# A change to a kernel

A Trainium2 kernel in Tile. Each change is traced through the code before it is run; then its result is given, and at the end why.

## The inputs

From the reference program:

~~~python
D_MODEL = 1024
BATCH = 1
SEQ = 1024
DEPTH = 2
N_MIXERS = 2
EXPAND = 2
D_INNER = EXPAND * D_MODEL
A_CHUNK = 128
A_GROUPS = 8
A_GROUP_DIM = D_INNER // A_GROUPS
B_HEADDIM = 64
B_HEADS = D_INNER // B_HEADDIM
B_GROUPS = 8
B_HEADS_PER_GROUP = B_HEADS // B_GROUPS
B_STATE = 128
B_CONV = 4
B_CHUNK = 128
B_GN = B_GROUPS * B_STATE
B_CONV_DIM = D_INNER + 2 * B_GN
B_IN_DIM = D_INNER + B_CONV_DIM + B_HEADS
N_A_LAYERS = (DEPTH + 1) // N_MIXERS
N_B_LAYERS = DEPTH // N_MIXERS
NORM_EPS = 1e-6
LN_EPS = 1e-5
kernel_name = "hybrid_sgu_ssd_interleaved"
_drawn_inputs = setup_inputs
def setup_inputs(seed: int = 0) -> dict:
    key = jax.random.key(seed)
    ks = jax.random.split(key, 20)
    f32 = jnp.float32
    nA, nB = N_A_LAYERS, N_B_LAYERS
    x = jax.random.normal(ks[0], (BATCH, SEQ, D_MODEL), f32)
    norm_w = 1.0 + 0.02 * jax.random.normal(ks[1], (DEPTH, D_MODEL), f32)
    final_norm_w = 1.0 + 0.02 * jax.random.normal(ks[2], (D_MODEL,), f32)
    a_w_in = jax.random.normal(ks[3], (nA, D_MODEL, 3 * D_INNER), f32) * D_MODEL ** -0.5
    a_ln_w = 1.0 + 0.02 * jax.random.normal(ks[4], (nA, D_INNER), f32)
    a_ln_b = 0.02 * jax.random.normal(ks[5], (nA, D_INNER), f32)
    a_w_s = jax.random.normal(ks[6], (nA, A_GROUPS, A_CHUNK, A_CHUNK), f32) * A_CHUNK ** -0.5
    a_b_s = 1.0 + 0.1 * jax.random.normal(ks[7], (nA, A_GROUPS, A_CHUNK), f32)
    a_w_out = jax.random.normal(ks[8], (nA, D_INNER, D_MODEL), f32) * D_INNER ** -0.5
    b_w_in = jax.random.normal(ks[9], (nB, D_MODEL, B_IN_DIM), f32) * D_MODEL ** -0.5
    b_conv_w = jax.random.normal(ks[10], (nB, B_CONV, B_CONV_DIM), f32) * B_CONV ** -0.5
    b_conv_b = 0.02 * jax.random.normal(ks[11], (nB, B_CONV_DIM), f32)
    dt0 = jnp.exp(jax.random.uniform(ks[12], (nB, B_HEADS), f32, np.log(1e-3), np.log(1e-1)))
    b_dt_bias = dt0 + jnp.log(-jnp.expm1(-dt0))
    b_a_log = jnp.log(jax.random.uniform(ks[13], (nB, B_HEADS), f32, 1.0, 16.0))
    b_d_skip = 1.0 + 0.1 * jax.random.normal(ks[14], (nB, B_HEADS), f32)
    b_norm_w = 1.0 + 0.02 * jax.random.normal(ks[15], (nB, D_INNER), f32)
    b_w_out = jax.random.normal(ks[16], (nB, D_INNER, D_MODEL), f32) * D_INNER ** -0.5
    return {"x": x, "norm_w": norm_w, "final_norm_w": final_norm_w,
            "a_w_in": a_w_in, "a_ln_w": a_ln_w, "a_ln_b": a_ln_b, "a_w_s": a_w_s, "a_b_s": a_b_s,
            "a_w_out": a_w_out,
            "b_w_in": b_w_in, "b_conv_w": b_conv_w, "b_conv_b": b_conv_b, "b_dt_bias": b_dt_bias,
            "b_a_log": b_a_log, "b_d_skip": b_d_skip, "b_norm_w": b_norm_w, "b_w_out": b_w_out}
def setup_inputs(seed=0):
    import zlib
    import numpy as np
    out = dict(_drawn_inputs(seed))
    spreads = {}
    factors = {'final_norm_w': 2.783,
     'a_ln_w': 7.191,
     'a_ln_b': 6.761,
     'b_conv_b': 3.19,
     'b_norm_w': 4.342}
    for name, (base, spread) in spreads.items():
        noise = np.random.default_rng([zlib.crc32(name.encode()), seed]).standard_normal(out[name].shape)
        drawn = base * np.exp(spread * noise) if base else spread * noise
        out[name] = __import__('jax').numpy.asarray(drawn.astype(out[name].dtype))
    for name, factor in factors.items():
        out[name] = (out[name] * factor).astype(out[name].dtype)
    return out
~~~

## The kernel

This version passes the check below. Parts that the changes do not touch are left out, as marked.

~~~python
from contextlib import ExitStack, nullcontext
import concourse.bass as bass
import concourse.tile as tile
from concourse import mybir
from concourse.masks import make_identity
from concourse._compat import with_exitstack
F32 = mybir.dt.float32
F32R = mybir.dt.float32r
AF = mybir.ActivationFunctionType
ALU = mybir.AluOpType
PSUM = bass.MemoryType.PSUM
DRAM = bass.MemoryType.DRAM
P = 128
T = 1024
D = 1024
DI = 2048
NT = T // P
KD = D // P
KI = DI // P
G = 8
# ... lines 21 to 45 left out
):
# ... lines 47 to 50 left out
    b_w_in, b_w_out = b_w_in[0], b_w_out[0]
    cst = ctx.enter_context(tc.tile_pool(name="cst", bufs=1))
    sb = ctx.enter_context(tc.tile_pool(name="sb", bufs=1))
# ... lines 54 to 56 left out
    dr = ctx.enter_context(tc.tile_pool(name="dr", bufs=1, space=DRAM))
    def s8(shape, name, dt=F32):
        return sb.tile(shape, dt, name=name, tag="s8", bufs=16)
    def q4(shape, name):
        return sb.tile(shape, F32, name=name, tag="q4", bufs=6)
    def k2(shape, name, dt=F32):
        return sb.tile(shape, dt, name=name, tag="k2", bufs=3)
    def k1(shape, name):
        return sb.tile(shape, F32, name=name, tag="k1", bufs=3)
    def tiny(shape, name):
        return sb.tile(shape, F32, name=name, tag="tiny", bufs=8)
    def wr(shape, name="wr"):
        return sb.tile(shape, F32, name=name, tag="wr", bufs=4)
    def wh(shape):
        return sb.tile(shape, F32R, name="wh", tag="wh", bufs=3)
    def wl(shape):
        return sb.tile(shape, F32R, name="wl", tag="wl", bufs=3)
    def acc(name):
        return ps[0].tile([P, 512], F32, name=name, tag="acc", bufs=6)
    def acc2(name):
        return ps[0].tile([P, 2, 512], F32, name=name, tag="acc2", bufs=2)
    n_sm = [2]
    def sm(name):
        return ps[0].tile([P, 512], F32, name=name, tag="sm", bufs=n_sm[0])
# ... lines 81 to 84 left out
    def split(hi, lo, src, eng=None, sign=1.0):
# ... lines 86 to 89 left out
        return (eng or nc.vector).tensor_tensor(out=lo, in0=src, in1=hi.bitcast(F32), op=ALU.subtract)
    def load_raw(srcs, kt):
        raw = wr([P, kt, sum(s.shape[1] for s in srcs)])
# ... lines 93 to 98 left out
    def load_w(srcs, kt):
        raw = load_raw(srcs, kt)
        hi, lo = wh(raw.shape), wl(raw.shape)
        split(hi, lo, raw)
        return hi, lo
    def mm3(o, l, r, start, stop, more=False):
        kw = dict(skip_group_check=more)
        nc.tensor.matmul(out=o, lhsT=l[0], rhs=r[0], start=start, stop=False, **kw)
        nc.tensor.matmul(out=o, lhsT=l[0], rhs=r[1], start=False, stop=False, **kw)
        nc.tensor.matmul(out=o, lhsT=l[1], rhs=r[0], start=False, stop=stop, **kw)
# ... lines 109 to 121 left out
    def rsqrt(dst, src, scale, eps, n, rows=P):
# ... lines 123 to 130 left out
    nc.gpsimd.affine_select(out=mask, in_=ones, pattern=[[1, P]], compare_op=ALU.is_ge,
                            fill=0.0, base=0, channel_multiplier=-1)
# ... lines 133 to 139 left out
    class Block:
        def __init__(self, H, W, token_major, done, eng=nc.vector, cols=256):
# ... lines 142 to 144 left out
        def load(self, kh, j):
            self.b[kh, j] = load_raw(self.W(kh, j), 4)
# ... lines 147 to 156 left out
        def prep(self, n, lo=None):
            b, TT = self.b, self.eng.tensor_tensor
            if n in (4, 6):
                self.sums()
            if n == 4:
                TT(out=b[1, 0], in0=b[1, 0], in1=self.t2, op=ALU.subtract)
            if n == 7:
                TT(out=b[0, 1], in0=b[1, 1], in1=b[0, 1], op=ALU.subtract)
            src = {1: b[0, 0], 2: b[1, 0], 4: b[1, 0], 7: b[0, 1], 3: b[1, 1]}.get(n)
            if src is None:
                src = self.t1 if n == 5 else self.t2
            h_, l_ = wh([P, 4, self.cols]), wl([P, 4, self.cols])
            split(h_, l_, src, lo)
            self.Y[n] = (h_, l_)
# ... lines 171 to 225 left out
    def v_block(gp):
        def done(name, i, a, b):
# ... lines 228 to 239 left out
        def W(kh, j):
# ... lines 241 to 244 left out
    def head():
        blk = v_block(0)
        V, S, G = nc.vector, nc.scalar, nc.gpsimd
        TTv, TTg = V.tensor_tensor, G.tensor_tensor
        rows, F, TP, ss, rs = {}, {}, {}, {}, {}
# ... lines 250 to 282 left out
        def lo(name, t, src):
            h_, l_ = part(name, t)
# ... lines 285 to 287 left out
        def yhi(n, src, eng=S.copy):
            blk.Y[n] = (wh([P, 4, 256]), wl([P, 4, 256]))
            eng(out=blk.Y[n][0], in_=src)
        def ylo(n, src, eng=TTv):
            eng(out=blk.Y[n][1], in0=src, in1=blk.Y[n][0].bitcast(F32), op=ALU.subtract)
        def again(t):
            h_, l_ = part("A12", t)
# ... lines 295 to 301 left out
        def s4(t, eng=TTg):
# ... lines 303 to 313 left out
        for kh, j in ((0, 0), (1, 0), (0, 1), (1, 1)):
# ... lines 315 to 392 left out
        for kh, j in ((0, 0), (1, 0), (0, 1), (1, 1)):
# ... lines 394 to 422 left out
    bnw = lambda c, th: par[:, (160, 208)[th] + c:(161, 209)[th] + c]
    convb = lambda c: par[:, 176 + c:177 + c]
    for gp in range(G // 2):
# ... lines 426 to 429 left out
        if gp == 1:
            ws = q4([P, G, P], "ws")
            nc.sync.dma_start(out=ws, in_=a_w_s[0].rearrange("g t s -> t g s"))
            nc.gpsimd.affine_select(out=ws, in_=ws, pattern=[[0, G], [-1, P]], compare_op=ALU.is_ge,
                                    fill=0.0, base=0, channel_multiplier=1)
# ... lines 435 to 437 left out
            addb_d = dr.tile([P, G, 2, P], F32, name="addb_d")
            for h in range(2):
                tp = sm("tp")
# ... lines 441 to 445 left out
                tp = sm("tp")
                nc.tensor.matmul(out=tp, lhsT=ones, rhs=wc, start=True, stop=True)
                ab = q4([P, 4, 2, P], "ab")
# ... lines 449 to 460 left out
    for g in range(G):
        v = s8([P, NT, 256], "v")
# ... lines 463 to 470 left out
        y = s8([P, 2, T], "y")
        def done_zu(name, i, a, b):
# ... lines 473 to 475 left out
            if j == 0:
# ... lines 477 to 479 left out
                nc.scalar.activation(ym, a, AF.Silu)
# ... lines 481 to 483 left out
        Block(HS, lambda kh, j: [a_w_in[kh * 512:(kh + 1) * 512, j * DI + g * 256:j * DI + (g + 1) * 256]],
              False, done_zu).run(behind={6: normalize})
        for m in range(2):
            c = g * 2 + m
            for th in range(2):
                mx = sm("mx")
# ... lines 490 to 498 left out
        yd = dr.tile([P, 2, T], F32, name=f"y_d{g}")
        y_d.append(yd)
        nc.gpsimd.dma_start(out=yd, in_=y)
    class Out:
        ORDER = (1, 7, 2, 6, 4, 5, 3)
        def __init__(self, src, w, scale, res, accs, keep, ran):
# ... lines 505 to 511 stand in the diff
            return self.half(th, nb)[tt]
        def load_a(self, i, kh, c):
            if c % 2 == 0:
                self.A[i, kh, c // 2] = s8([P, 4, 512], "ya")
            raw = self.a(i, kh, c)
            g = 4 * kh + c
            src = self.src[g][:, :, i * 512:(i + 1) * 512]
# ... lines 519 to 525 stand in the diff
        def load_b(self, kh, nb, q):
            t = self.B[kh, nb, q] = s8([P, 4, 512], "wb")
            nc.sync.dma_start(out=t, in_=self.wv(kh, nb, q))
        def b12_plus(self, kh, q):
            t = self.B[0, 1, q]
            nc.scalar.mul(t, t, -1.0)
            nc.gpsimd.dma_start(out=t, in_=self.wv(kh, kh, q), accum_op=ALU.add)
        def a(self, i, kh, c):
            return self.A[i, kh, c // 2][:, 2 * (c % 2):2 * (c % 2) + 2, :]
        def b(self, kh, nb, c):
            return self.B[kh, nb, c // 2][:, 2 * (c % 2):2 * (c % 2) + 2, :]
        def prep(self, n, c):
            if (n, c) in self.ops:
                return
            self.fetch(n, c)
# ... lines 541 to 546 stand in the diff
            split(xh, xl, x, sign=-1.0 if n == 6 else 1.0)
# ... lines 548 to 553 stand in the diff
            elif n == 7:
                if c == 0:
                    self.b12_plus(1, 1)
                self.add(B(0, 0, c), y)
            elif n == 2:
                nc.scalar.mul(y, y, -1.0)
        def add(self, dst, src):
            nc.gpsimd.dma_start(out=dst, in_=src, accum_op=ALU.add)
# ... lines 562 to 567 stand in the diff
                self.add(A(0, 1, c), A(0, 0, c))
            elif n == 4:
                if c % 2 == 0:
                    self.b12_plus(0, c // 2)
                self.add(A(1, 0, c), A(1, 1, c))
        def fetch(self, n, c):
            need = {1: (("a", 0, 0), ("b", 0, 0), ("b", 0, 1)), 11: (("a", 0, 0), ("b", 0, 0)),
                    2: (("a", 0, 1), ("b", 1, 0)), 22: (("a", 1, 1),), 4: (("b12", 0, 1),),
                    5: (("b", 1, 1),)}.get(n, ())
            if n in ((4,) if self.scale is None else (1, 11)):
                need += ("a", 1, 0),
            for kind, i, k in need:
                at = kind, i, k, c if kind == "a" else c // 2
                if at not in self.had:
                    self.had.add(at)
                    (self.load_a if kind == "a" else self.load_b)(*at[1:])
        def product(self, n, hook=None):
            if n in (1, 2, 5):
                self.acc[n] = self.accs(n)
            if n == 4:
                t = s8([P, 4, 512], "u")
# ... lines 589 to 594 left out
            for c in range(4):
                self.prep(n, c)
                at = seq.index((n, c)) + 1
                if at < len(seq) and seq[at][0] in self.ran:
                    self.prep(*seq[at])
# ... lines 600 to 602 left out
                X, Y = self.ops.pop((n, c))
                for i in range(4):
                    for k in range(2):
                        mm3(o[i], [m[:, k, i * P:(i + 1) * P] for m in X], [m[:, k, :] for m in Y],
# ... lines 607 to 616 left out
                    yield
        def prep_last(self, c):
            if c % 2 == 0:
                self.Y3.append((s8([P, 4, 512], "yh", F32R), s8([P, 4, 512], "yl", F32R)))
            s_ = slice(2 * (c % 2), 2 * (c % 2) + 2)
            split(self.Y3[-1][0][:, s_], self.Y3[-1][1][:, s_], self.b(1, 1, c))
        def prep_unit(self, i, eng=None):
            h_, l_ = wh([P, 8, P]), wl([P, 8, P])
            for q in range(2):
                s_ = slice(4 * q, 4 * q + 4)
                split(h_[:, s_], l_[:, s_], self.A[0, 1, q][:, :, i * P:(i + 1) * P], eng)
            self.ops[3, i] = h_, l_
        def last_mm(self, i):
            o = self.acc[3] = self.acc[5]
            Yh, Yl = zip(*self.Y3)
            if (3, i) not in self.ops:
                self.prep_unit(i)
            X = self.ops.pop((3, i))
# ... lines 635 to 637 left out
        def post(self, n, i):
# ... lines 639 to 653 left out
            if n in (2, 4, 5, 3):
                th, nb = {2: (0, 0), 4: (1, 0), 5: (1, 1), 3: (0, 1)}[n]
                r = self.row(th, i, nb)
                self.soon(n, i, lambda: nc.vector.tensor_tensor(out=r, in0=a, in1=r, op=ALU.add))
                self.soon(n, i + 1, lambda: self.square(th, i, nb))
        def flush(self):
            while self.late:
                self.late.pop(0)()
        def soon(self, n, i, f):
            if i < 3 or n in (5, 3):
                f()
            else:
                self.late.append(f)
        def square(self, th, tt, nb):
# ... lines 668 to 671 left out
            nc.scalar.activation(junk, self.row(th, tt, nb), AF.Square, accum_out=ss[:, nb:nb + 1])
            if nb == 0:
# ... lines 674 to 684 left out
        def rstd_b(self, th, tt):
            ss = self.ss.pop((th, tt))
            rsqrt_b(ss[:, 3:4], ss[:, 2:3], self.guess.pop((th, tt)), 1)
            return ss[:, 3:4]
    h1_d = [dr.tile([P, D], F32, name=f"h1_d{t}") for t in range(NT)]
    ao = Out(y_d, a_w_out, None, lambda t, nb: xr[t][:, nb * 512:(nb + 1) * 512],
             lambda n: [f("ao") for f in {1: (acc, acc, acc, acc), 2: (acc, acc, sm, sm), 5: (sm, sm, acc, acc)}[n]],
             True, Out.ORDER)
    H2 = {}
    nwb = q4([P, D], "nwb")
    nc.sync.dma_start(out=nwb, in_=norm_w[1, :].partition_broadcast(P))
    f01_d = dr.tile([P, 4, 512], F32, name="f01_d")
    def store_h1(th, tt, nb):
        nc.scalar.dma_start(out=h1_d[th * 4 + tt][:, nb * 512:(nb + 1) * 512], in_=ao.row(th, tt, nb))
    def hook_a(n, c):
        if n == 7:
            ao.fetch(2, c), ao.fetch(22, c)
        elif n in (2, 6, 4):
            if n > 2:
                ao.fetch({6: 4, 4: 5}[n], c)
            ao.sums(n, c)
    for n in (1, 7, 2, 6, 4):
        for _ in ao.product(n, hook_a):
            pass
# ... lines 709 to 718 left out
    for f in range(2):
        nc.sync.dma_start(out=dsk[f * 64:(f + 1) * 64, :], in_=dskv[f].partition_broadcast(64))
    nA = hv[:, 2:3]
    nc.scalar.activation(nA, hv[:, 1:2], AF.Exp)
    nc.vector.tensor_scalar(nA, nA, -1.0, None, ALU.mult)
    c0 = DI + DI + 2048
# ... lines 725 to 731 stand in the diff
            if u is not None:
# ... lines 733 to 744 stand in the diff
        w1 = k2([P, 8, 64], "wdt", F32R)
        split(w1[:, :, 0:32], w1[:, :, 32:64], raw)
        nc.vector.tensor_tensor(out=raw[:, 4:8], in0=raw[:, 4:8], in1=raw[:, 0:4], op=ALU.subtract)
        w0 = sb.tile([P, 4, 64], F32R, name="wdt", tag="k1", bufs=3)
        split(w0[:, :, 0:32], w0[:, :, 32:64], raw[:, 4:8])
        return [w1[:, 0:4], w0], [w1[:, 0:4], w1[:, 4:8]]
    def dt_mm(th, w):
        pd = sm("pd")
        for kh in range(2):
            X = H2[(("S1", "A22"), ("A11", "A12"))[th][kh]]
# ... lines 755 to 759 left out
    def dt_post(th, pd):
        part = k2([32, 512], "part")
        nc.scalar.copy(out=part, in_=pd[32:64, :])
        nc.vector.tensor_tensor(out=part, in0=pd[0:32, :], in1=part, op=ALU.add)
        for j in range(2):
# ... lines 765 to 771 stand in the diff
        TTv, TTg = V.tensor_tensor, Gp.tensor_tensor
        blk = zb[0]
        nrm, F, TP, S3, st = {}, {}, {}, {}, {}
        def norm(th, tt, rs):
            row = nrm[th, tt] = q4([P, D], "nrm")
            for nb in (0, 1) if th else (1, 0):
                cl = slice(nb * 512, (nb + 1) * 512)
                V.scalar_tensor_tensor(row[:, cl], ao.row(th, tt, nb), rs, nwb[:, cl], ALU.mult, ALU.mult)
        def tr(th, tt):
            tp = [acc("tp") for _ in range(2)]
# ... lines 782 to 786 left out
        def part(name, tt):
            return [m[:, :, tt * P:(tt + 1) * P] for m in H2[name]]
        def hi(name, tt, src):
            S.copy(out=part(name, tt)[0], in_=src)
        def lo(name, tt, src):
            h_, l_ = part(name, tt)
            TTv(out=l_, in0=src, in1=h_.bitcast(F32), op=ALU.subtract)
        def first(tt):
            if tt == 0:
                H2.update(new_H(("A11", "A12")))
            if tt % 2 == 0:
                st["f"] = s8([P, 2, 2, 4, P], "f")
            F[1, tt] = st["f"][:, tt % 2]
# ... lines 800 to 803 left out
        def second(tt):
            if tt == 0:
                H2.update(new_H(("A22", "S1", "S2", "S3", "S4")))
# ... lines 807 to 827 left out
        def rs(tt):
            return ao.rstd_b(0, tt)
        for n, _ in enumerate(ao.product(5)):
# ... lines 831 to 834 left out
        for kh, j in ((0, 0), (1, 0), (0, 1), (1, 1)):
            blk.load(kh, j)
# ... lines 837 to 882 left out
        blk.eng = V
        blk.prep(4)
        blk.eng = Gp
# ... lines 886 to 911 left out
        for kh, j in ((0, 0), (1, 0), (0, 1), (1, 1)):
# ... lines 913 to 934 left out
    V = nc.vector
# ... lines 936 to 977 left out
        for i, src in enumerate((dt, dte, cs)):
# ... lines 979 to 983 left out
        tok_of.update(tok=tok, decb=decb)
# ... lines 985 to 990 left out
    def conv_ops(dst, src, ch, halo=None):
# ... lines 992 to 1000 left out
    def xbc_block(kind, gs):
        held, halos = {}, {}
# ... lines 1003 to 1006 left out
        def W(kh, j):
            return [b_w_in[kh * 512:(kh + 1) * 512, c:c + n] for c, n in cols(j)]
        def out(th, i, j, src, halo=None):
            if kind == "x":
                g, m, c = gs[j], i, cols(j)[0][0] + i * P
            else:
                g, m, c = gs[i], 2 + j, cols(j)[i][0]
            dst = k2([P, 512], "xc")
            for op in conv_ops(dst, src, (c - DI) // P, halo):
                op()
            nc.scalar.activation(dst, dst, AF.Silu)
            nc.scalar.dma_start(out=xbc_d[g][:, th, m, :], in_=dst)
        def done(name, i, a, u):
# ... lines 1020 to 1034 left out
        b.wide = True
        return b
    def rest_a21():
        raw = s8([P, 4, 512], "f01")
# ... lines 1039 to 1042 left out
    sts = [{} for _ in range(G)]
    queue = []
    def drain(n=1):
        for _ in range(min(n, len(queue))):
            for f in queue.pop(0):
                f()
    def projections():
        seq = [(g, kind) for g in plain for kind in ("x", "bc")]
        raw, W = {}, {}
# ... lines 1052 to 1054 left out
        def load(i, kh):
            if i < len(seq):
                c = cols(*seq[i])
                r = slice(kh * 512, (kh + 1) * 512)
                raw[i, kh] = load_raw([b_w_in[r, c[0]:c[0] + 256]] if seq[i][1] == "x" else
                                      [b_w_in[r, k:k + P] for k in c], 4)
        def prep(i, kh):
            if i < len(seq):
                W[i, kh] = wh([P, 4, 256]), wl([P, 4, 256])
                split(*W[i, kh], raw.pop((i, kh)), nc.gpsimd if i else V)
                load(i + 1, kh)
        def push(g, kind, m, a):
            if m == 0:
                sts[g][kind] = s8([P, 2, T], kind)
            ops = conv_ops(sts[g][kind][:, m, :], a.rearrange("p a b -> p (a b)"), (cols(g, kind)[m] - DI) // P)
            n = len(queue)
            ops = [[o] for o in ops]
            if queue:
                queue[-1] += ops.pop(0)
            queue.extend(ops)
            if m == 1:
                queue.append([lambda: nc.scalar.activation(sts[g][kind], sts[g][kind], AF.Silu)])
            return len(queue) - n
        for kh in range(2):
            load(0, kh)
        yield
        for kh in range(2):
            prep(0, kh)
        yield
        last = 0
        for i, (g, kind) in enumerate(seq):
            for m in range(2):
                drain(len(queue) - last)
                ab = acc2("ab")
                for kh in range(2):
                    for th in range(2):
                        for k in range(4):
                            mm3(ab[:, th, :], [w[:, k, m * P:(m + 1) * P] for w in W[i, kh]],
                                [h_[:, k, :] for h_ in H2[f"A{2 - th}{kh + 1}"]], kh == 0 and k == 0,
                                kh == 1 and k == 3)
                            if (kh, th, k) == (1, 1, 3):
                                last = push(g, kind, m, ab)
                            if k % 2:
                                yield
                    if (m, kh) == (0, 1):
                        prep(i + 1, 0)
                    elif (m, kh) == (1, 0):
                        prep(i + 1, 1)
    pj = projections()
    for gs in (SPILT[:2], SPILT[2:]):
        for g in gs:
            xbc_d[g] = dr.tile([P, 2, 4, 512], F32, name=f"xbc_d{g}")
        xbc_block("x", gs).run(unit=convolve)
        if gs[0]:
            zb[3].eng = nc.gpsimd
            zb[3].run(unit=convolve, lo=nc.gpsimd)
        xbc_block("bc", gs).run(behind={6: rest_a21, 5: lambda: next(pj)} if gs[0] else {},
                                unit=convolve)
    next(pj)
    while len(todo) > LEFT:
        convolve()
    new_psum("ps_b")
# ... lines 1117 to 1135 stand in the diff
    def prefetch(g, th):
        st = sts[g]
        if g in xbc_d:
# ... lines 1139 to 1146 stand in the diff
                    out=ze[f * 64:(f + 1) * 64, 2 + pt].rearrange("p (c l) -> p c l", c=4),
                    in_=ecs_d[4 * th:4 * th + 4, 4 * g + 2 * pt + f, :].partition_broadcast(64))
    class Scan:
# ... lines 1150 to 1166 stand in the diff
            src = cs_d[c, 4 * self.g:4 * self.g + 4, :].rearrange("h l -> (h l)")
            nc.sync.dma_start(out=t.rearrange("p h l -> p (h l)"), in_=src.partition_broadcast(P))
        def pe_a(self, c):
            tp = self.tp[c] = sm("tp")
            for i, m in enumerate((0, 1, 2)):
                nc.tensor.transpose(out=tp[:, i * P:(i + 1) * P], in_=self.x(m, c), identity=ident)
            nc.tensor.matmul(out=tp[:, 384:512], lhsT=self.x(2, c), rhs=self.x(3, c), start=True, stop=True)
        def decay(self, c):
            wl = self.wl[c]
            for j in range(4):
                nc.scalar.activation(wl[:, j, :], wl[:, j, :], AF.Relu, scale=-1.0,
                                     bias=tokc(2, c, self.g)[:, j:j + 1])
            nc.scalar.activation(wl, wl, AF.Exp, scale=-1.0)
        def tokens(self, c):
            g, tp = self.g, self.tp.pop(c)
            w = self.cw[c] = q4([P, 1024], "cw")
            xdt, xdw = (w[:, i * 256:(i + 1) * 256].rearrange("p (h d) -> p h d", h=4) for i in range(2))
            V.tensor_tensor(out=xdt, in0=tp[:, 0:256].rearrange("p (h d) -> p h d", h=4),
                            in1=tokc(0, c, g).unsqueeze(2).broadcast_to([P, 4, 64]), op=ALU.mult)
            V.tensor_tensor(out=w[:, 640:768], in0=tp[:, 384:512], in1=mask, op=ALU.mult)
            if c < 7:
                nc.scalar.copy(out=w[:, 512:640], in_=tp[:, 256:384])
                nc.gpsimd.tensor_tensor(out=xdw, in0=xdt,
                                        in1=tokc(1, c, g).unsqueeze(2).broadcast_to([P, 4, 64]), op=ALU.mult)
        def weights(self, c):
            wl = self.wl[c]
            V.tensor_tensor(out=wl, in0=wl, in1=self.cw[c][:, 640:768].unsqueeze(1).broadcast_to([P, 4, P]),
                            op=ALU.mult)
        def pe_b(self, c):
            w, wl = self.cw[c], self.wl.pop(c)
            yy = sm("yy")
            for j in range(4):
                pt, f = j // 2, j % 2
                nc.tensor.matmul(out=yy[f * 64:(f + 1) * 64, pt * P:(pt + 1) * P], lhsT=w[:, j * 64:(j + 1) * 64],
                                 rhs=wl[:, j, :], start=True, stop=True)
            if c > 0:
                for pt in range(2):
                    nc.tensor.matmul(out=yy[:, 256 + pt * P:384 + pt * P],
                                     lhsT=self.state[c - 1][:, pt * P:(pt + 1) * P], rhs=self.x(3, c),
                                     start=True, stop=True)
            sp = None
            if c < 7:
                sp = sm("sp")
                nc.tensor.matmul(out=sp[:, 0:256], lhsT=w[:, 512:640], rhs=w[:, 256:512], start=True, stop=True)
            self.ps[c] = yy, sp
        def carry(self, c):
            if 0 < c < 7:
                s_ = self.state[c] = k1([P, 256], "state")
                db = tok_of["decb"][:, c * NH + 4 * self.g:c * NH + 4 * self.g + 4]
                self.eng.tensor_tensor(out=s_.rearrange("p (h d) -> p h d", h=4),
                                       in0=self.state[c - 1].rearrange("p (h d) -> p h d", h=4),
                                       in1=db.unsqueeze(2).broadcast_to([P, 4, 64]), op=ALU.mult)
        def update(self, c):
            if c == 0:
                self.state[0] = k1([P, 256], "state")
                V.tensor_copy(out=self.state[0], in_=self.ps[0][1][:, 0:256])
            elif c < 7:
                V.tensor_tensor(out=self.state[c], in0=self.ps[c][1][:, 0:256], in1=self.state[c], op=ALU.add)
        def out(self, c):
            yy, t2 = self.ps.pop(c)[0], self.cw[c][:, 768:1024].rearrange("p (m l) -> p m l", m=2)
            if c > 0:
                t1 = k1([P, 2, P], "t1")
                V.tensor_tensor(out=t1, in0=yy[:, 256:512].rearrange("p (m l) -> p m l", m=2),
                                in1=self.st["ze", c // 4][:, 2:4, c % 4 * P:c % 4 * P + P], op=ALU.mult)
            for pt in range(2):
                V.scalar_tensor_tensor(t2[:, pt, :], self.x(pt, c), dsk[:, 2 * self.g + pt:2 * self.g + pt + 1],
                                       yy[:, pt * P:(pt + 1) * P], ALU.mult, ALU.add)
            if c > 0:
                self.eng.tensor_tensor(out=t2, in0=t2, in1=t1, op=ALU.add)
        def gate(self, c):
            t2 = self.cw.pop(c)[:, 768:1024].rearrange("p (m l) -> p m l", m=2)
            return self.eng.tensor_tensor(out=self.z(c), in0=self.z(c), in1=t2, op=ALU.mult)
# ... lines 1239 to 1251 stand in the diff
                                     rhs=self.sq[:, m, h * 256:(h + 1) * 256], start=m == 0, stop=m == n - 1)
            self.sr = sb.tile([P, 256], F32, name="srow", tag="k1", bufs=3)
            for h in range(2):
                nc.scalar.copy(out=self.sr[h * 64:h * 64 + 1], in_=pr[h * 64:h * 64 + 1, 0:256])
        def sum_c(self, th):
            nc.sync.dma_start(out=ss_d[self.g, th * 512:(th + 1) * 512].rearrange("(h t) -> h t", h=2),
                              in_=self.sr[0:65:64])
    def group_rstd(g, t0, n):
        c = n // P
        sv = tiny([P, 8], "sv")[:, 0:c]
        nc.sync.dma_start(out=sv, in_=ss_d[g, t0:t0 + n].rearrange("(p c) -> p c", c=c))
        behind = lambda i: nullcontext() if i is None else tc.issue_after(i.ins)
        got = []
        def guess(after=None):
            with behind(after):
                nc.vector.tensor_scalar(sv, sv, 1.0 / 256, NORM_EPS, ALU.mult, ALU.add)
                got.append(rsqrt_a(sv, c))
        def tail(after=None, queue=nc.gpsimd):
            rv = tiny([P, 8], "rvv")[:, 0:c]
            with behind(after):
# ... lines 1272 to 1306 stand in the diff
                ran[0] += 1
        def at(f, n, *a):
            if 0 <= n < N:
                g, c = chunks[n]
                if g not in scan:
                    scan[g] = Scan(g, nc.gpsimd)
                getattr(scan[g], f)(c, *a)
        prefetch(0, 0)
        project(AHEAD // 2 + 1)
        while todo:
            convolve()
        for n in range(2):
            at("load", n)
        drain(1)
        for n in range(2):
            at("decay", n)
        drain(len(queue))
        at("pe_a", 0), at("tokens", 0), at("weights", 0)
        drain(len(queue))
        project(AHEAD)
# ... lines 1327 to 1335 stand in the diff
            if n > 0:
                at("weights", n + 1)
            at("decay", n + 2)
            at("carry", n + 1)
            at("tokens", n + 2)
            at("gate", n)
            drain()
# ... lines 1343 to 1349 stand in the diff
                elif c % 4 == 1:
                    sc.sum_a()
                elif c % 4 == 2:
                    sc.sum_b()
                else:
                    sc.sum_c(th)
            if g > 0:
                if c == 4:
                    rs[g] = group_rstd(g - 1, 0, T)
                elif c == 6:
                    rs[g][0]()
                elif c == 7:
# ... lines 1362 to 1409 stand in the diff
        nc.sync.dma_start(out=outr[th * 4 + tt][:, 0:512], in_=l)
        nc.vector.scalar_tensor_tensor(r, r, rs, fnwb[:, 512:], ALU.mult, ALU.mult)
        nc.sync.dma_start(out=outr[th * 4 + tt][:, 512:], in_=r)
    def weigh_left(th):
        for tt in range(4):
# ... lines 1415 to 1441 stand in the diff
            if (n, c) == (2, 0):
                bo.fetch(2, 2)
                rs7.extend(group_rstd(G - 1, 512, 512))
                rs7[0]()
                bo.fetch(22, 0)
            elif (n, c) == (2, 1):
                bo.fetch(2, 3)
                rs7[1](None, nc.scalar)
                bo.fetch(22, 1)
                bo.sums(2, 0)
            elif (n, c) == (2, 2):
                bo.fetch(22, 2)
                bo.sums(2, 1)
            elif (n, c) == (2, 3):
                bo.fetch(22, 3)
                bo.sums(2, 2)
            elif n in (6, 4):
                if (n, c) == (6, 0):
                    bo.sums(2, 3)
                if c % 2:
                    bo.fetch({6: 4, 4: 5}[n], c - 1)
                bo.sums(n, c)
                if (n, c) == (6, 2):
                    weigh_left(0)
            elif n == 5:
                bo.prep_last(c)
                if c == 1:
# ... lines 1469 to 1474 stand in the diff
                pass
        bo.prep_unit(1)
        r1 = bo.rstd_half(1)
        for tt in range(4):
            bo.last_mm(tt)
            if 0 < tt < 3:
                bo.prep_unit(tt + 1)
            if tt:
                bo.post(3, tt - 1)
                bo.rstd_a(0, tt - 1)
            finish_b(1, tt, r1[:, tt:tt + 1])
            if tt:
                finish_b(0, tt - 1, bo.rstd_b(0, tt - 1))
        bo.post(3, 3)
        bo.rstd_a(0, 3)
        finish_b(0, 3, bo.rstd_b(0, 3))
    fnwb = q4([P, D], "fnwb")
    nc.sync.dma_start(out=fnwb, in_=final_norm_w.partition_broadcast(P))
    with tc.manual_schedule():
        into_end()
_INS = ['x', 'norm_w', 'final_norm_w', 'a_w_in', 'a_ln_w', 'a_ln_b', 'a_w_s', 'a_b_s', 'a_w_out', 'b_w_in',
        'b_conv_w', 'b_conv_b', 'b_dt_bias', 'b_a_log', 'b_d_skip', 'b_norm_w', 'b_w_out']
_OUTS = [((1, 1024, 1024), 'float32')]
def kernel(**inputs):
# ... lines 1499 to 1501 left out
    from concourse import mybir as _mybir
    from concourse.bass_utils import run_bass_kernel_spmd as _run
    nc = _bacc.Bacc("TRN2", target_bir_lowering=False, num_devices=1)
    arrays, args = {}, []
    for name in _INS:
        a = _np.ascontiguousarray(inputs[name])
        arrays[f"in_{name}_dram"] = a
        args.append(nc.dram_tensor(f"in_{name}_dram", a.shape, _mybir.dt.from_np(a.dtype), kind="ExternalInput").ap())
    for i, (shape, dtype) in enumerate(_OUTS):
        dt = _mybir.dt.from_np(_np.dtype(dtype))
        args.append(nc.dram_tensor(f"out_{i}_dram", shape, dt, kind="ExternalOutput").ap())
# ... lines 1513 to 1517 left out
~~~

## The check

Each version is built for the chip and then run in the instruction-level simulator with its race detector on. The run must end, and the outputs must be finite and agree with the reference within bounds. A version can fail by a data race, a semaphore race, a deadlock, NaN or inf, wrong values, a read of memory that it has not written, or a refusal by the build. The simulator fills memory that was never written with NaN and refuses most reads of bytes that still belong to an earlier tile. Tile gives a tile its slot at its first write; tiles of one tag take their slots in the order in which the code first writes them, while other ready work may be reordered; a deadlock over slots is found when the kernel is built.

## Change 1, to the kernel above

~~~diff
--- before.py
+++ after.py
@@ -505,7 +505,7 @@
             self.src, self.w, self.scale, self.res, self.accs, self.keep = src, w, scale, res, accs, keep
             self.ran, self.had, self.late = ran, set(), []
             self.A, self.B, self.ops, self.acc, self.u, self.ss, self.guess = {}, {}, {}, {}, {}, {}, {}
-            self.Y3 = []
+            self.Y3, self.raw = [], {}
         def half(self, th, nb):
             return self.u[{(0, 0): "u1", (0, 1): "u2", (1, 0): "c21", (1, 1): "u3"}[th, nb]]
         def row(self, th, tt, nb):
@@ -519,7 +519,10 @@
             if self.scale is None:
                 nc.sync.dma_start(out=raw, in_=src)
             else:
-                self.scale(raw, src, g, i)
+                self.raw[i, kh, c] = self.scale(raw, src, g, i)
+        def ready(self, *at):
+            if at in self.raw:
+                self.raw.pop(at)()
         def wv(self, kh, nb, q):
             r = kh * 1024 + q * 512
             return self.w[r:r + 512, nb * 512:(nb + 1) * 512].rearrange("(k p) n -> p k n", p=P)
@@ -541,6 +544,7 @@
             A, B = self.a, self.b
             (i, j), (k, l) = {1: ((0, 0), (0, 0)), 7: ((0, 0), (0, 1)), 2: ((0, 1), (1, 0)),
                               6: ((0, 0), (0, 0)), 4: ((1, 1), (1, 0)), 5: ((1, 0), (0, 1))}[n]
+            self.ready(i, j, c)
             x, y = A(i, j, c), B(k, l, c)
             xh, xl = (sb.tile([P, 2, 512], F32R, name=m, tag="wr", bufs=4) for m in ("xh", "xl"))
             yh, yl = wh([P, 2, 512]), wl([P, 2, 512])
@@ -548,6 +552,7 @@
             split(yh, yl, y)
             self.ops[n, c] = (xh, xl), (yh, yl)
             if n == 1:
+                self.ready(1, 0, c)
                 self.add(x, self.src[c][:, :, 512:1024] if self.scale is None else A(1, 0, c))
                 if c == 2:
                     self.b12_plus(1, 0)
@@ -562,6 +567,7 @@
         def sums(self, n, c):
             A, B = self.a, self.b
             if n == 2:
+                self.ready(1, 1, c)
                 self.add(A(0, 0, c), A(1, 1, c))
             elif n == 6:
                 self.add(B(1, 0, c), B(0, 0, c))
@@ -725,7 +731,6 @@
     dtr = cst.tile([P, 256], F32, name="dtr")
     z_d = [dr.tile([P, 2, T], F32, name=f"z_d{g}") for g in range(G)]
     def z_block(b, eng=nc.vector):
-        wide = 256 if b < 3 else 128
         def done(name, i, a, u):
             th, j = 2 - int(name[1]), int(name[2]) - 1
             zt = k2([P, 512], "zt")
@@ -733,12 +738,11 @@
                 nc.vector.tensor_tensor(out=zt, in0=a, in1=u, op=ALU.add)
                 a = zt
             nc.scalar.activation(zt, a, AF.Silu)
-            g, m = (2 * b + j, i) if b < 3 else (6, j)
-            nc.gpsimd.dma_start(out=z_d[g][:, m, th * 512:(th + 1) * 512], in_=zt)
+            nc.gpsimd.dma_start(out=z_d[2 * b + j][:, i, th * 512:(th + 1) * 512], in_=zt)
         def W(kh, j):
-            c = 512 * b + j * wide
-            return [b_w_in[kh * 512:(kh + 1) * 512, c:c + wide]]
-        return Block(H2, W, False, done, eng, wide)
+            c = 512 * b + j * 256
+            return [b_w_in[kh * 512:(kh + 1) * 512, c:c + 256]]
+        return Block(H2, W, False, done, eng)
     def dt_load():
         raw = wr([P, 8, 32])
         nc.sync.dma_start(out=raw, in_=b_w_in[:, c0:c0 + 32].rearrange("(k p) n -> p k n", p=P))
@@ -765,7 +769,7 @@
             q = th * 2 + j
             nc.scalar.activation(dtr[q * 32:(q + 1) * 32, :], part[:, j * 256:(j + 1) * 256], AF.Identity,
                                  bias=hv[0:32, 0:1])
-    SPILT, AHEAD, LEFT = (0, 1, 3, 5), 16, 4
+    SPILT, AHEAD, LEFT, LAST, FIRST = (0, 1, 3, 5), 16, 4, 53, 26
     zb = [z_block(b) for b in range(4)]
     def into_b():
         V, S, Gp = nc.vector, nc.scalar, nc.gpsimd
@@ -1117,19 +1121,6 @@
     def tokc(v, c, g):
         q, j = c // 2, c % 2
         return tok_of["tok"][:, v, j, q * 32 + 4 * g:q * 32 + 4 * g + 4]
-    def z_last(Z):
-        c = (G - 1) * 256
-        W = [load_w([b_w_in[kh * 512:(kh + 1) * 512, c:c + 256]], 4) for kh in range(2)]
-        for th in range(2):
-            az = acc2("az")
-            for kh in range(2):
-                for m in range(2):
-                    for k in range(4):
-                        mm3(az[:, m, :], [w[:, k, m * P:(m + 1) * P] for w in W[kh]],
-                            [h_[:, k, :] for h_ in H2[f"A{2 - th}{kh + 1}"]], kh == 0 and k == 0, kh == 1 and k == 3)
-                    if (kh, m) == (1, 1):
-                        nc.scalar.activation(Z[:, :, th * 512:(th + 1) * 512], az, AF.Silu)
-                    yield
     gd = []
     ss_d = dr.tile([G, T], F32, name="ss_d")
     rs_d = dr.tile([G, T], F32, name="rs_d")
@@ -1139,8 +1130,7 @@
             t = st["xbc", th] = s8([P, 4, 512], "xbc")
             nc.sync.dma_start(out=t, in_=xbc_d[g][:, th])
         ze = st["ze", th] = s8([P, 4, 512], "ze")
-        if g < G - 1:
-            nc.sync.dma_start(out=ze[:, 0:2], in_=z_d[g][:, :, th * 512:(th + 1) * 512])
+        nc.sync.dma_start(out=ze[:, 0:2], in_=z_d[g][:, :, th * 512:(th + 1) * 512])
         for f in range(2):
             for pt in range(2):
                 nc.sync.dma_start(
@@ -1150,17 +1140,12 @@
         def __init__(self, g, eng):
             self.g, self.st, self.eng = g, sts[g], eng
             self.wl, self.tp, self.cw, self.ps, self.state = {}, {}, {}, {}, {}
-            if g < G - 1:
-                gd.append(dr.tile([P, 2, T], F32, name=f"g_d{g}"))
-            else:
-                gd.append(self.st["Z"])
+            gd.append(dr.tile([P, 2, T], F32, name=f"g_d{g}"))
         def x(self, m, c):
             if self.g in xbc_d:
                 return self.st["xbc", c // 4][:, m, c % 4 * P:c % 4 * P + P]
             return self.st["x" if m < 2 else "bc"][:, m % 2, c * P:(c + 1) * P]
         def z(self, c, n=1):
-            if self.g == G - 1:
-                return self.st["Z"][:, :, c * P:(c + n) * P]
             return self.st["ze", c // 4][:, 0:2, c % 4 * P:(c % 4 + n) * P]
         def load(self, c):
             t = self.wl[c] = k2([P, 4, P], "wl")
@@ -1239,13 +1224,11 @@
         def squares(self, th):
             sq = self.sq = q4([P, 2, 512], "gsq")
             nc.scalar.activation(sq, self.z(4 * th, 4), AF.Square)
-            if self.g < G - 1:
-                nc.sync.dma_start(out=gd[self.g][:, :, th * 512:(th + 1) * 512], in_=self.z(4 * th, 4))
+            nc.sync.dma_start(out=gd[self.g][:, :, th * 512:(th + 1) * 512], in_=self.z(4 * th, 4))
         def sum_a(self):
             nc.gpsimd.tensor_tensor(out=self.sq[:, 0, :], in0=self.sq[:, 0, :], in1=self.sq[:, 1, :], op=ALU.add)
-        def sum_b(self):
+        def sum_b(self, n=1):
             pr = sm("pr")
-            n = 1 if self.g < G - 1 else 2
             for m in range(n):
                 for h in range(2):
                     nc.tensor.matmul(out=pr[h * 64:h * 64 + 1, 0:256], lhsT=ones[:, 0:1],
@@ -1272,35 +1255,53 @@
                 rsqrt_b(rv, sv, got[0], c)
             queue.dma_start(out=rs_d[g, t0:t0 + n].rearrange("(p c) -> p c", c=c), in_=rv)
         return guess, tail
-    def last_steps():
-        sc = Scan(G - 1, V)
-        def a(c):
-            sc.load(c), sc.pe_a(c), sc.decay(c), sc.tokens(c), sc.weights(c)
-        a(0)
-        yield
-        for c in range(8):
-            if c < 7:
-                a(c + 1)
-                yield
-            sc.pe_b(c), sc.carry(c), sc.update(c), sc.out(c)
-            last = sc.gate(c)
-            if c == 1:
-                prefetch(G - 1, 1)
-                rs = group_rstd(G - 2, 0, T)
-            if c in (2, 3):
-                rs[c - 2](last)
-            if c % 4 == 3:
-                sc.squares(c // 4), sc.sum_b(), sc.sum_c(c // 4)
-            if c == 3:
-                half = group_rstd(G - 1, 0, 512)
-            if c in (4, 5):
-                half[c - 4](last)
+    rbs = {}
+    def weights(g, th):
+        if (g, th) not in rbs:
+            n = 2 - g % 2 if g < G - 2 else 1
+            t = q4([P, 2, 512], "rb")
+            nc.sync.dma_start(out=t[:, 0:n], in_=rs_d[g:g + n, th * 512:(th + 1) * 512].partition_broadcast(P))
+            for k in range(n):
+                rbs[g + k, th] = t[:, k]
+        return rbs[g, th]
+    def gscale(raw, src, g, th):
+        rb = weights(g, th)
+        nc.sync.dma_start(out=raw, in_=src)
+        def scale():
+            for m in range(2):
+                V.scalar_tensor_tensor(raw[:, m, :], raw[:, m, :], bnw(2 * g + m, th), rb, ALU.mult, ALU.mult)
+        return scale
+    outr = out.rearrange("(c p) d -> c p d", p=P)
+    def accs_b(n):
+        if n == 1:
+            return [t[:, i, :] for t in [acc2("bo") for _ in range(2)] for i in range(2)]
+        return [sm("bo") for _ in range(4)]
+    bo = Out(gd, b_w_out, gscale, lambda t, nb: h1_d[t][:, nb * 512:(nb + 1) * 512], accs_b, False, (1, 7, 2))
+    def bo_first():
+        yield from bo.product(1, lambda n, c: bo.fetch(1, min(c + 2, 3)))
+        for n, _ in enumerate(bo.product(7)):
+            if n in (4, 8, 12):
+                bo.fetch(2, n // 4 - 1)
             yield
     def scans():
-        chunks = [(g, c) for g in range(G - 1) for c in range(8)]
+        chunks = [(g, c) for g in range(G) for c in range(8)]
         N = len(chunks)
-        scan, rs, ran = {}, {}, [0]
+        scan, rs, ran = {}, {}, [0, 0]
         total = 32 * len(plain)
+        first = bo_first()
+        def fill(n, f):
+            upto = min(total, AHEAD + (total - AHEAD) * (n + f) / LAST)
+            if ran[0] < total - 4 <= upto:
+                project(total - 4)
+                for c in range(2):
+                    bo.fetch(1, c)
+            if ran[0] < total <= upto:
+                project(total)
+                bo.prep(1, 0)
+            project(upto)
+            while ran[1] < FIRST * (n + f - LAST - 1) / (N - LAST - 1):
+                next(first)
+                ran[1] += 1
         def project(upto):
             while ran[0] < upto:
                 next(pj, None)
@@ -1327,9 +1328,8 @@
         at("pe_a", 1), at("tokens", 1), at("weights", 1)
         at("load", 2)
         for n, (g, c) in enumerate(chunks):
-            want = lambda f: AHEAD + (total - AHEAD) * (n + f) // N
             at("pe_b", n)
-            project(want(.5))
+            fill(n, .5)
             at("pe_a", n + 2)
             at("update", n)
             at("out", n)
@@ -1343,7 +1343,17 @@
             at("load", n + 3)
             p = g if c >= 4 else g - 1
             th = 0 if c >= 4 else 1
-            if p >= 0:
+            if n >= N - 4:
+                sc = scan[G - 1]
+                if c == 4:
+                    sc.squares(0), sc.sum_a()
+                elif c == 5:
+                    sc.sum_b(), sc.sum_c(0)
+                elif c == 6:
+                    half = group_rstd(G - 1, 0, 512)
+                else:
+                    half[0](), half[1]()
+            elif p >= 0:
                 sc = scan[p]
                 if c % 4 == 0:
                     sc.squares(th)
@@ -1362,48 +1372,14 @@
                     rs[g][1](None, nc.sync)
             if c == 0:
                 prefetch(g, 1)
-            if c == 4:
+            if c == 4 and g < G - 1:
                 prefetch(g + 1, 0)
-            project(want(1))
-        project(total)
-        sc = scan[G - 2]
-        drain(len(queue))
-        sc.squares(1), sc.sum_a(), sc.sum_b(), sc.sum_c(1)
-    def interleave(a, na, b, nb):
-        ia = 0
-        for i in range(nb):
-            next(b, None)
-            while ia * nb < (i + 1) * na:
-                next(a, None)
-                ia += 1
-        for _ in b:
-            pass
-        for _ in a:
-            pass
+            fill(n, 1)
+        sc = scan[G - 1]
+        sc.squares(1), sc.sum_b(2), sc.sum_c(1)
+        return first
     with tc.manual_schedule():
-        scans()
-    rbs = {}
-    def weights(g, th):
-        if (g, th) not in rbs:
-            n = min(2 - g % 2, G - 1 - g) or 1
-            t = q4([P, 2, 512], "rb")
-            nc.sync.dma_start(out=t[:, 0:n], in_=rs_d[g:g + n, th * 512:(th + 1) * 512].partition_broadcast(P))
-            for k in range(n):
-                rbs[g + k, th] = t[:, k]
-        return rbs[g, th]
-    def gscale(raw, src, g, th):
-        rb = weights(g, th)
-        if g < G - 1:
-            nc.sync.dma_start(out=raw, in_=src)
-            src = raw
-        for m in range(2):
-            V.scalar_tensor_tensor(raw[:, m, :], src[:, m, :], bnw(2 * g + m, th), rb, ALU.mult, ALU.mult)
-    outr = out.rearrange("(c p) d -> c p d", p=P)
-    def accs_b(n):
-        if n == 1:
-            return [t[:, i, :] for t in [acc2("bo") for _ in range(2)] for i in range(2)]
-        return [sm("bo") for _ in range(4)]
-    bo = Out(gd, b_w_out, gscale, lambda t, nb: h1_d[t][:, nb * 512:(nb + 1) * 512], accs_b, False, (1, 7, 2))
+        first = scans()
     def finish_b(th, tt, rs):
         l, r = bo.row(th, tt, 0), bo.row(th, tt, 1)
         nc.scalar.activation(l, l, AF.Identity, scale=rs)
@@ -1415,27 +1391,6 @@
             r = bo.row(th, tt, 0)
             last = nc.vector.tensor_tensor(out=r, in0=r, in1=fnwb[:, 0:512], op=ALU.mult)
         return last
-    def bo_first():
-        yield from bo.product(1)
-        for n, _ in enumerate(bo.product(7)):
-            if n in (4, 8, 12):
-                bo.fetch(2, n // 4 - 1)
-            yield
-    NZ = 3
-    prev = sts[G - 1]
-    prev["Z"] = s8([P, 2, T], "Z")
-    zl = z_last(prev["Z"])
-    last_ssd = last_steps()
-    for _ in range(NZ):
-        next(zl)
-    for c in range(2):
-        bo.fetch(11, c)
-    for _ in range(8 - NZ):
-        next(last_ssd)
-        next(zl)
-    for _ in zl:
-        pass
-    interleave(last_ssd, 9 + NZ, bo_first(), 32)
     def into_end():
         rs7 = []
         def hook(n, c):
@@ -1469,6 +1424,8 @@
                     weigh_left(1)
                 if c == 3:
                     bo.prep_unit(0)
+        for _ in first:
+            pass
         bo.ran = Out.ORDER
         for n in (2, 6, 4, 5):
             for _ in bo.product(n, hook):
~~~

### Trace

1. The diff, hunk by hunk.
 - `Out.__init__`: new dict `self.raw`.
 - `load_a`: `self.scale(...)` now returns a closure kept under `(i, kh, c)`; `ready(*at)` pops and runs it.
 - `prep`: `self.ready(i, j, c)` before `x, y` are split; for n == 1 also `self.ready(1, 0, c)`. `sums` n == 2: `self.ready(1, 1, c)`.
 - `z_block`: block 3 becomes a 256-wide block for groups 6 and 7, so `z_d[7]` is now written.
 - Constants `LAST = 53`, `FIRST = 26`.
 - `z_last` is removed; `prefetch`, `Scan.__init__`, `z`, `squares` lose the special case for g = 7, so tags s8 ("ze") and DRAM `g_d7` replace "Z".
 - `sum_b(n=1)` takes the number of halves `m` of `self.sq` that are summed.
 - `last_steps`, `interleave` and the code between the scans and `into_end` are removed; `weights`, `gscale`, `bo`, `bo_first` move before `scans`.
 - `scans` runs 64 chunks, with `fill` mixing projections and the `bo_first` generator; the remainder of `first` is drained in `into_end`.

2. `z_block(3)`: `c = 512*3 + j*256` gives columns 1536 to 2047, within DI = 2048. `z_d[2*3+j]` gives 6 and 7, each with `i` = 0, 1. `Block(..., cols=256)` is the default width. With i in 0..1 and th in 0..1, all of `z_d[7]` is written before group 7 reads it. The block `zb[3]` runs with `unit=convolve, lo=nc.gpsimd` as it did; the wide block is the same shape as blocks 0 to 2. The weight tiles `wh([P,4,256])` have the usual size. This closes.

3. Is each scaled operand scaled exactly once before its use? Entries by (i, kh): A(0,0), A(0,1), A(1,0), A(1,1). For bo, fetch with `n in (1, 11)` adds ("a",1,0). Product 1: `fetch(1,c)` loads A(0,0) and A(1,0); `prep(1,c)` has (i,j)=(0,0), so `ready(0,0,c)`, then `ready(1,0,c)`, then `add(x, A(1,0,c))`. Product 7 uses A(0,0) after that sum. Product 2 uses A(0,1) with `ready(0,1,c)`. `sums(2,c)` runs `ready(1,1,c)` before `add(A(0,0),A(1,1))`. Later 6 and 4: A(0,0), A(1,1), already popped. `sums(6)` adds A(0,1) into... `self.add(A(0, 1, c), A(0, 0, c))`; A(0,1,c) was made ready by prep(2,c). Product 5 takes A(1,0), ready since prep 1. The first pass `ao` has scale None, leaving `raw` empty, so `ready` does nothing. Closes.

4. Is `ready(1,1,c)` called before its fetch? The hook at (2,0) fetches (22,0); at (2,1) it fetches (22,1) and then calls `sums(2,0)`. At (2,2): fetch (22,2), `sums(2,1)`. At (2,3): `sums(2,2)`; at (6,0): `sums(2,3)`. Each follows its fetch. `prep(2,c)` calls `self.fetch(2,c)` itself. Closes.

5. Group norm rows: when are `rs_d` rows read and written? `fetch(1,c)` needs A(0,0,c) for g = c and A(1,0,c), g = c, both with kh = 0: groups 0 to 3. `weights(g,th)`: n = 2 - g%2 for g < 6, so g = 0 reads rows 0 and 1. Rows are written in chunk c = 7 of group g for g-1, over all T. The first `bo.fetch(1,0)` comes when `total - 4 <= upto`. Here plain has 4 groups, so total = 128: `upto = 16 + 112*(n+f)/53`; 124 is reached at n+f = 51.1, hence n = 51, f = .5 gives 124.8. At n = 51, g = 6, c = 3; rows through group 4 were written at n = 47. Rows 0 to 3 exist. Closes.

6. Product 7's hooks and product 2: `bo.fetch(2, k)` reads groups 4, 5, 6 for k = 0, 1, 2, th = 0. For g = 4, n = 2 reads rows 4, 5. For g = 6, n = 1 reads row 6; for g = 7, row 7. Row 5 is written at group 6's c = 7, n = 55; row 6 at group 7's c = 7, n = 63. `ran[1]` counts next calls: required `26*(n+f-54)/10`. Product 1 takes 16 yields or so (32 for two products by the old `interleave(..., 32)`). At n = 63, f = .5 the bound is 24.7, giving ran = 25; at f = 1 it gives 26. `bo.fetch(2,n//4-1)` at enumeration 4, 8, 12 of product 7, that is next calls 16+5 = 21, 25, 29. Call 21 fetches g = 4, after n = 55: bound above 20 at n+f > 61.7. Fine. Call 25 fetches g = 5, reusing rb from g = 4 (row 5), loaded. Its source is `g_d5`, fully written by group 6's c = 0. Call 29 falls in `into_end`, past the loop: g = 6, row 6, th = 0. It was written by `rs[7][1]` at n = 63. `gd[6]` th = 1 was written at n = 56. All writers precede.

7. Is `rs[g]` still done for g = 7 under the changed tail? `if g > 0: if c == 4: rs[7] = group_rstd(6, 0, T)`. ss_d[6] th = 1 is written by `sum_c(1)` for p = 6 at n = 59 (c = 3, below N-4 = 60). Group 7's th = 0: at n = 60 `squares(0), sum_a()`; n = 61 `sum_b(), sum_c(0)`; n = 62 `group_rstd(7, 0, 512)`; n = 63 `half[0](), half[1]()`. `sum_b` default 1 agrees with `sum_a`; final `sum_b(2)` sums m = 0, 1 without `sum_a`. At the end `group_rstd(7, 512, 512)` is in the hook at (2,0). `fetch(2,3)` at (2,1) reads row 7 th = 0, written at n = 63. `fetch(22,3)` reads row 7 th = 1 after `rs7[1]`. Values close.

8. `squares(0)` at n = 60 reads z(0..3) of group 7, gated by n = 59; `gate` for n = 60 writes z(4) in ze,1. Final `squares(1)` comes after gate 63. Prefetch(7,1) is at n = 56. Nothing calls `prefetch(8,0)` because of `g < G - 1`. `at(...)` beyond 63 is guarded by `0 <= n < N`. Closes.

9. Slots of s8, 16. H2 holds A11..A22 and perhaps more (`hi, lo` pairs). How many slots are live once bo starts? s8 slot is 8 KiB: P x 2048 F32. Each H2 part [P,4,512] hi and lo is two slots, so A11, A12, A21, A22 hold 8 slots until the last steps of the projections. Scan: group 7's bundle, ze twice = 2; x and bc for plain groups = 2 per group; plain is {2, 4, 6, 7}. At n = 51: H2 8, group 6 x, bc, ze0, ze1 (4), group 7 x, and bc in progress (2), and the tile of `tok` and `decb` (1): 15. `fetch(1,0)` then takes A(0,0,0), A(1,0,0) and B(0,0,0), B(0,1,0): 4, making 19 over 16. The order matters: the tile is given a slot at first write, waiting for the release of older tiles.

10. Would that wait form a cycle? `fetch(1,0)` after project(124) occurs with H2 still read by the last 4 steps. The last 4 steps are items 124 to 127, each two k of kh = 1; for the last m the remaining reads are `W[i,1]` against A22 for th = 0 and part of A12: with `A{2-th}{kh+1}`, th = 0 is A22, th = 1 is A12. In steps 124 to 127 (kh = 1, th 0 then 1, k pairs: four yields) only A22 and A12 are read; kh = 0 finished, so A21 and A11 (4 slots) are free. Four loads therefore fit: 8-4+7+4 = 15. `fetch(1,1)` shares A(0,0,0) (c//2)... but `load_a` allocates only at c even, and B at c//2 = 0 is `had`. So 4 slots exactly.

11. The next demands: `prep(1,0)` after project(128) frees A22 and A12: 4 more. n + f for 128 is 53, so n = 52, f = 1. Prefetch(7,0) at n = 52 (c = 4) adds ze0 of group 7: ze0 of group 6 was last used by squares(0) at n = 52. Live at 53: group 6 x, bc, ze0 or ze1, group 7 x, bc, ze0, the tile of `tok` and `decb`, plus bo 4 = 11 or 12. `fetch(1,2)` by the hook adds A(0,0,1), A(1,0,1), B(0,0,1), B(0,1,1): 16 or fewer. By then n >= 54; at n = 56 group 6's x, bc and ze0 are free and ze1 of group 7 comes: x, bc, ze0, ze1 = 4, plus 8 bo, plus the tile of `tok` and `decb`, plus group 6's ze1 until squares(1) = 14. Product 7 fetches (2,0): A(0,1,0), B(1,0,0): 15; (2,2) in `into_end`: 2 more, with scan tiles released. Further "u" tiles by post come from s8: `self.u` u1 at product 1's ending and u2 at product 7's.

12. How many "u" tiles arrive in `bo_first`? The post of product 1 needs u1, product 7 later u2 via `self.u`; old code had the same products while Z, ze and scan tiles were live. `if n == 4: t = s8(...,"u")` adds for n = 4 only before its loop; the lines 589 to 594 are left out. At the end of product 1 (call 16, n near 60) live: scan 4, the tile of `tok` and `decb`, bo 8, u1: 14; call 21: 16 or fewer; product 7's result at call 32 in `into_end`, when scan tiles are done after `squares(1)`. This fits within 16.

13. PSUM: `sm` under "ps_b", acc2 for the projections and for bo: `accs_b(1)` takes two acc2 (2 banks each = 4 banks). Projection's last `ab` is consumed by `push` operations in `queue`; are these drained before bo's matmuls? `push` happens before yields at (1,1,3), and `drain()` is called once per chunk from n = 52. The queue holds the conv ops after project(128): ops per m from `conv_ops`, one per drain. Product 1 starts at n+f > 54 with two acc2 slots. If ab readers are queued after the first write of "bo" acc2, the PE waits on a slot while later Vector operations remain behind in program order.

14. Does a cycle arise there? The order under `manual_schedule` is the code order. The first matmul of bo at `next(first)`, n = 54 f = .5: bound 26*0.5/10 > 0, so one call. `yield` comes inside product once per i; o[0], o[1] are of the first acc2, o[2], o[3] of the second. The last two `ab` tiles are m = 0 and m = 1 of group 7's "bc". m = 1 was pushed at step 128 or so, at n = 52 f = 1. `drain()` at n = 53 takes one entry and at n = 54 comes after `fill(54,.5)`. The entries of a push: conv_ops of [P,1024], of which the first may be merged; lines 992 to 1000 are left out, so the count reading PSUM is not visible. The first acc2 slot belongs to m = 0, whose ops are drained by `drain(len(queue) - last)` before m = 1. The second is written a call or more later: o[2] comes at i = 2, and one call per about .38 of a chunk. With `yield` per i or per i pair, i = 2 is reached at call 2 to 3, n+f near 54.5 to 55. By then drains at n = 53 and 54 have run plus the merged first.

15. Does 4-tap convolution exceed that? B_CONV = 4 taps means about four Vector operations plus possibly a bias, one entry each. After project(128), n = 52, f = 1, entries of m = 1 number about three to four past the merge, then the Silu. The push actually happens at the fourth k of (1,1): `last = push` precedes the yield of step 128, hence within project(128). `fill(52, 1)` gives upto = 128.0: 16 + 112*53/53 = 128, so it lands at n = 52. Drains: n = 53 one, n = 54 one, n = 55 one. If each op reads PSUM `a`, the third would sit behind bo's write of the second acc2 slot.

16. Would that hang? PE waits for release of `ab`; the release needs a Vector operation placed later in Vector's order. Vector's earlier work between: `update`, `out` of n = 54, 55 read `yy`, `sp` from PE, which come after the bo matmul in PE's order. So a hang is possible if such ops remain queued. When does bo call 3 fall? `ran[1] < 2.6*(n+f-54)`: at n+f = 54.5, bound 1.3: calls 1, 2; at 55 bound 2.6: call 3; at 55.5 bound 3.9: call 4; at 56 bound 5.2: calls 5, 6. Each call of `product` covers one c's quarter: 16 calls per product is four per c, one per i. A generator runs to its yield, so call 3 executes i = 2. It falls in `fill(54, 1)`, after drains of n = 53 and n = 54. Two entries plus the merge: three operations of m = 1 done.

17. Is the merge available? `if queue: queue[-1] += ops.pop(0)` needs a nonempty queue; before m = 1's push, `drain(len(queue) - last)` leaves `last` entries, that is m = 0's, drained one per chunk in the interval. A m half takes 8 steps; steps go at 112/53 = 2.1 per chunk, so about 4 drains between pushes, and `last` about 4 leaves it near empty. The count of taps past the merge is in left-out lines, as is which of them read PSUM. The margin cannot be settled from printed lines; a halo-free whole-row convolution of four taps with bias in the first would make four operations, the fourth drained at n = 55, after call 3.

18. That fourth operation needs a reader of `ab`. With ops `[o]` of four taps and an empty queue, drains at 53, 54 do two only. The passing version ran `drain(len(queue))` after project(total), and there no bo matmul preceded it; this text has no such full drain between project(total) and `next(first)`. Group 7's own "bc" Silu must also be issued before `pe_a` of chunk 56 at n = 54: `at("pe_a", n + 2)` reads `self.x(2, c)` and `x(3, c)` from `st["bc"]` at n = 54, after `fill(54, .5)`.

19. Entries from m = 1: four taps plus the Silu. `pe_a(56)` is issued at n = 54, before that chunk's `drain()`. Drains after the push at n = 52's `fill(52,1)`: only the one at n = 53. Then convolution results and Silu for bc are issued after the transpose that reads them, unless the queue had at most one entry. Tile would then let `pe_a(56)` read `bc[:, 1]` partly convolved or never written. `pe_a` transposes x(2) (bc m = 0, written but not Silu'd) and multiplies by x(3) (bc m = 1).

20. Can anything issue them sooner? The `drain(len(queue) - last)` in `projections` runs at the start of each m; after the last there is no further m, and `next(pj, None)` ends. `project(total)` with `ran[0]`: two `next(pj)` calls came before (the load and prep yields), so step 128 is the last yield exactly. `project` holds only `next(pj, None)` and the count. For the earlier plain group 6, its bc finishes at step 96, n+f = 37.9, ten chunks before 48; so only group 7 is close.

21. The Silu entry is always a separate queue entry, plus at least one tap entry unless all merge; `conv_ops` yields a list iterated as several `op()`. With one Silu entry and two or more tap entries, one drain cannot suffice. The pacing at step 128 is thus at least two chunks short unless the queue drains faster. The exact step of the push is when (kh, th, k) == (1, 1, 3): the same iteration as the 128th yield, hence not earlier.

22. Weighing: spaces, DRAM rows and scaling close. The first fault met in program order is `pe_a(56)` at n = 54 reading group 7's "bc", with row m = 1's remaining taps and the Silu still in `queue`. The tile's slot is assigned and its m = 1 region has been written by the first tap, so the read is of finite, unfinished data: no NaN, and the dependency tracker orders the later Silu after the read. The forecast is wrong values, with the PSUM slot cycle of step 16 as the rival; that cycle depends on left-out operation counts.

Verdict before the run: it gives wrong values (chance of passing: 35 in 100).

### Result

The version deadlocked.

~~~text
DeadlockException: Deadlock detected!
Tile bo_11442 (needed by I-11517, InstMatmult from kernel.py::106) is waiting for a slot of tag 'acc2' of pool 'ps_b' (bufs=2); all of that tag's slots are held by ab_11164, bo_11441.
Tile wl_11559 (needed by I-11560, InstDMACopy from kernel.py::1153) is waiting for a slot of tag 'k2' of pool 'sb' (bufs=3); all of that tag's slots are held by wl_11351, wl_11429, wl_11506.
If the tiles on a line above must be live at the same time, raise bufs= for their tag or give some of them another tag.
  line 1470, in kernel: with _tile.TileContext(nc) as tc:
~~~

## Trying a fix

Step 16 found this cycle: I-11517 would first write `bo_11442`, but ab_11164 keeps its acc2 slot because convolution entries reading it are still in `queue`. The wl_11559 line likely follows from the stalled PE. The repair must issue every entry before bo; this also orders step 19's Silu.

~~~diff
--- before.py
+++ after.py
@@ -1298,4 +1298,5 @@
             if ran[0] < total <= upto:
                 project(total)
+                drain(len(queue))
                 bo.prep(1, 0)
             project(upto)
~~~

Projection step 128 has made its push when `project(total)` returns, so the full drain issues all readers of both `ab` tiles and group 7's Silu before `next(first)` and `pe_a(56)`. Later `drain()` calls accept an empty queue. No tile is added. The remaining risk is a hidden slot wait: q4 reaches six with three cw, one gsq and two rb, and s8 rests on left-out `u` allocations. Both counts appear to fit, so passing is more likely than not. Chance of passing: 77 in 100.

The patched version passed the check.

The pass confirms that issuing the whole queue after `project(total)` removes the slot wait; it does not show that `pe_a(56)` alone would have given wrong values, and the patched version was not run on a chip. The patch cures the fault and keeps the change. It gives up spreading the last convolution entries over chunks 53 and later. A full drain just before the `while ran[1]` loop was not run; it would empty the queue at every call of `fill`, and so give up the spreading in all chunks. The repair did not have to issue every entry before bo, as was said above: the entries that read the second `ab` tile had to come before call 3, and the Silu and the taps before it had to come before `pe_a(56)`. The lines of `conv_ops` are left out, so the number of readers that were still queued is not printed.

## Why change 1 failed

The rule, from the section on the check and the message, is that a tile takes its slot at its first write; when all of the tag's slots are held, it gets one only after the last access to a tile that holds one has run. Storing an operation in `queue` does not issue it. Before the change, `project(total)` and `drain(len(queue))` stood ahead of any bo matmul.

The order of values has its own rule: the dependency tracker orders a read after the writes issued before it, so a Silu stored in `queue` cannot precede a read already issued.

On a chip. The build stops while the instructions are being ordered, so no program exists and nothing reaches a chip.

The trace in hindsight. The forecast was wrong in step 22. Steps 13 to 18 had reached the cycle, down to call 3 in `fill(54, 1)`, but it was ranked behind wrong values at `pe_a(56)`. A slot deadlock is found when the kernel is built, so it comes before any value. Program order was the wrong measure.

Step 17 called the margin open. The printed `B_CONV = 4`, the entries made by `[[o] for o in ops]` and the two single drains made a leftover reader the likely case.

Step 14 said one bo call at n = 54, f = .5; the bound is 1.3, so two calls run, as step 16 has it. Step 14 also said that `drain(len(queue) - last)` drains the entries of m = 0 before m = 1; it leaves exactly those, as step 17 says, and the four single drains at n = 49 to 52, between the two pushes, issue up to four of them. Step 16 put the results read by `update` and `out` of n = 54 behind the bo matmul of call 3; `pe_b` of chunk 54 is issued before `fill(54, .5)`, so only those of n = 55 are behind it. Step 16 also counted three operations of m = 1 done before call 3, and step 17 put the fourth at the drain of n = 55. A merged operation sits inside an entry that itself needs a drain, so the drains at n = 53 and n = 54 issue at most two operations of m = 1, and the fourth comes at n = 56 at the earliest.

Step 5 placed the first `bo.fetch(1, 0)` at n = 51, and steps 9 and 10 count slots from there. `project(upto)` runs until the whole number `ran[0]` is at least `upto`, so the bound 123.8 of `fill(50, 1)` already brings `ran[0]` to 124. The test `ran[0] < total - 4 <= upto` is then false at n = 51, and its block never runs. The first fetch comes from `bo.prep(1, 0)` at n = 52, f = 1; rows 0 to 3 exist there too.

The second fault, `pe_a(56)` issued at n = 54 ahead of the queued Silu, follows from the printed order, but its effect was not run, since the build stopped first. The patched version empties the queue at n = 52, before that point, so it does not have this fault.

To carry over. When work that takes slots of a PSUM tag is moved ahead of a full `drain` of deferred readers, list the readers of that tag's live tiles still in the queue at each new first write. A possible slot cycle should be ranked before any fault of values, since the build finds it first.
